# A change to a kernel

A Trainium2 kernel in Tile for eight cores. Each change is traced through the code before it is run; then its result is given, and at the end why.

## The inputs

From the reference program:

~~~python
D_MODEL = 1024
BATCH = 1
SEQ = 512
DEPTH = 1
N_MIXERS = 2
N_META = 16
N_HEADS = 16
HEAD_DIM = D_MODEL // N_HEADS
N_IDX_HEADS = 8
IDX_DIM = 64
TOPK_MAX = 256
Q_BLOCK = 128
REL_BUCKETS = 32
REL_MAX_DIST = 128
CONV_WIDTH = 31
D_FF = -(-8 * D_MODEL // (3 * 256)) * 256
LN_EPS = 1e-5
DEEPNORM_ALPHA = (2 * DEPTH) ** 0.25
DEEPNORM_BETA = (8 * DEPTH) ** -0.25
N_ATTN_LAYERS = (DEPTH + N_MIXERS - 1) // N_MIXERS
N_CONV_LAYERS = DEPTH // N_MIXERS
ATTN_W = N_HEADS * HEAD_DIM
SPLITS = [ATTN_W, 2 * ATTN_W, 3 * ATTN_W,
          3 * ATTN_W + N_IDX_HEADS * IDX_DIM,
          3 * ATTN_W + N_IDX_HEADS * IDX_DIM + IDX_DIM]
IN_W = SPLITS[-1] + N_IDX_HEADS
kernel_name = "hybrid_dsa_conformer_deepnorm"
_drawn_inputs = setup_float32
def setup_float32(seed: int = 0) -> dict:
    key = jax.random.key(0)
    ks = jax.random.split(key, 24)
    nrm = lambda k, shape, s: jax.random.normal(k, shape, jnp.float32) * s
    D = D_MODEL
    col_scale = jnp.ones((IN_W,), jnp.float32).at[2 * ATTN_W:3 * ATTN_W].set(DEEPNORM_BETA)
    return {
        "x": nrm(ks[0], (BATCH, SEQ, D), 1.0),
        "meta_tokens": nrm(ks[1], (N_META, D), 1.0),
        "rel_bias": nrm(ks[2], (REL_BUCKETS, N_HEADS), 0.5),
        "w_in_attn": nrm(ks[3], (N_ATTN_LAYERS, D, IN_W), D ** -0.5) * col_scale,
        "w_o_attn": nrm(ks[4], (N_ATTN_LAYERS, ATTN_W, D), ATTN_W ** -0.5 * DEEPNORM_BETA),
        "w_pw1": nrm(ks[5], (N_CONV_LAYERS, D, 2 * D), D ** -0.5),
        "b_pw1": nrm(ks[6], (N_CONV_LAYERS, 2 * D), 0.02),
        "w_dw": nrm(ks[7], (N_CONV_LAYERS, CONV_WIDTH, D), CONV_WIDTH ** -0.5),
        "b_dw": nrm(ks[8], (N_CONV_LAYERS, D), 0.02),
        "conv_ln_g": 1.0 + nrm(ks[9], (N_CONV_LAYERS, D), 0.02),
        "conv_ln_b": nrm(ks[10], (N_CONV_LAYERS, D), 0.02),
        "w_pw2": nrm(ks[11], (N_CONV_LAYERS, D, D), D ** -0.5 * DEEPNORM_BETA),
        "b_pw2": nrm(ks[12], (N_CONV_LAYERS, D), 0.02),
        "ln1_g": 1.0 + nrm(ks[13], (DEPTH, D), 0.02),
        "ln1_b": nrm(ks[14], (DEPTH, D), 0.02),
        "ffn_w_gate": nrm(ks[15], (DEPTH, D, D_FF), D ** -0.5),
        "ffn_w_up": nrm(ks[16], (DEPTH, D, D_FF), D ** -0.5),
        "ffn_w_down": nrm(ks[17], (DEPTH, D_FF, D), D_FF ** -0.5 * DEEPNORM_BETA),
        "ln2_g": 1.0 + nrm(ks[18], (DEPTH, D), 0.02),
        "ln2_b": nrm(ks[19], (DEPTH, D), 0.02),
    }
def setup_float32(seed=0):
    import zlib
    import numpy as np
    out = dict(_drawn_inputs(seed))
    spreads = {}
    factors = {'rel_bias': 2.711, 'ln1_b': 2.746, 'ln2_g': 2.907, 'ln2_b': 2.842}
    for name, (base, spread) in spreads.items():
        noise = np.random.default_rng([zlib.crc32(name.encode()), seed]).standard_normal(out[name].shape)
        drawn = base * np.exp(spread * noise) if base else spread * noise
        out[name] = __import__('jax').numpy.asarray(drawn.astype(out[name].dtype))
    for name, factor in factors.items():
        out[name] = (out[name] * factor).astype(out[name].dtype)
    return out
def setup_inputs():
    return {k: jnp.asarray(v).astype(jnp.bfloat16) for k, v in setup_float32(0).items()}
~~~

## The kernel

This version passes the check below. Lines that stand in the diff are not repeated here, as marked.

~~~python
import math
import numpy as np
import ml_dtypes
from concourse import mybir
import concourse.bass as bass
BF = mybir.dt.bfloat16
F32 = mybir.dt.float32
A = mybir.AluOpType
AF = mybir.ActivationFunctionType
X = mybir.AxisListType.X
G = [list(range(8))]
ALPHA = 2 ** 0.25
EPS = 1e-5
RND = 11
NEG = -1e30
# ... lines 16 to 22 stand in the diff
def _bucket(d):
    d = np.asarray(d)
    dd = np.maximum(d, 1).astype(np.float32)
    large = 16 + (np.log(dd / np.float32(16)) / np.float32(math.log(8.0)) * np.float32(16)).astype(np.int32)
    large = np.minimum(large, 31)
    return np.where(d < 16, d, large)
def _consts():
# ... lines 30 to 40 stand in the diff
    BS = (i[:, None] % 32 == i[None] % 32).astype(np.float32)
    M4 = (i[:, None] // 32 == np.arange(4)[None]).astype(np.float32)
    cf = np.concatenate([SW, BS, ep, M4], 1).astype(np.float32)
    caus = np.zeros((8, 128, 264), np.float32)
    oh = np.zeros((32, 1040), np.float32)
    u = np.arange(1040)
    oh[_bucket(np.maximum(527 - u, 0)), u] = 1.0
# ... lines 48 to 54 stand in the diff
SYNC = lambda: mybir.DependencyInfo(mybir.DependencyClass.Sync, mybir.DependencyReason.DATA)
def kernel(tc, ins, outs):
    nc = tc.nc
    cb_np, cf_np, caus_np, oh_np = _consts()
    cb_d = nc.inline_tensor(cb_np, "cb")
    cf_d = nc.inline_tensor(cf_np, "cf")
    caus_d = nc.inline_tensor(caus_np, "caus")
    oh_d = nc.inline_tensor(oh_np, "oh")
    W = ins["w_in_attn"][0]
    def after(inst, dep):
        tc.add_manual_dep(inst.ins, dep.ins.name, SYNC(), reason="dma order")
    with tc.sbuf_pool(name="sb", bufs=1) as sb, tc.sbuf_pool(name="wk", bufs=3) as wk, tc.psum_pool(name="ps", bufs=1) as ps, tc.manual_schedule():
        SL = [ps.tile([128, 1024], F32, name="S%d" % i) for i in range(2)]
        TF = ps.tile([128, 512], F32, name="TF")
        TB = TF[:].bitcast(BF)
        OA = ps.tile([128, 512], F32, name="OA")
        O = ps.tile([128, 512], F32, name="OB")
        Z = ps.tile([128, 512], F32, name="Z")
# ... lines 73 to 82 stand in the diff
        nc.sync.dma_start(out=mt[:], in_=ins["meta_tokens"][:, :])
        rb = sb.tile([32, 16], BF, name="rb")
        nc.sync.dma_start(out=rb[:], in_=ins["rel_bias"][:, :])
        wqi = sb.tile([128, 8, 512], BF, name="wqi", tag="qy")
        for i in range(4):
            nc.sync.dma_start(out=wqi[:, 2 * i:2 * i + 2, :], in_=W[256 * i:256 * i + 256, 3072:3584].rearrange("(k p) f -> p k f", p=128))
        oh = sb.tile([32, 1040], BF, name="oh")
        nc.sync.dma_start(out=oh[:], in_=oh_d[:, :])
        pid = nc.sync.partition_id()
        wkv = sb.tile([128, 3, 8, 128], BF, name="wkv")
        WO = (1024, 0, 2048)
# ... lines 94 to 100 stand in the diff
        nc.gpsimd.memset(qib[:], 0.0)
        def warm(n, out, dep=None, w=512):
            for i in range(n):
                m_ = nc.tensor.matmul(out[:, 0:w], fill[:, 0:128], fill[:, 0:w], start=True, stop=True)
                if i == 0 and dep is not None:
                    after(m_, dep)
        warm(4, Z[:])
        xTo = sb.tile([128, 8, 64], BF, name="xTo")
        for k in range(8):
            nc.tensor.transpose(TB[:, 64 * k:64 * k + 64], xo[:, 128 * k:128 * k + 128], ident[0:64, 0:64])
        nc.vector.tensor_copy(xTo[:].rearrange("p a b -> p (a b)"), TB[:, 0:512])
        warm(1, Z[:])
        pko = O[:, 0:64]
        for k in range(8):
            for b in range(2):
                nc.tensor.matmul(pko[64 * b:64 * b + 64, :], wki[:, k, 0:64], xTo[:, k, :], start=(k == 0), stop=(k == 7))
        kio = sb.tile([128, 64], BF, name="kio")
# ... lines 118 to 130 stand in the diff
        mhalf = sb.tile([128, 1], F32, name="mhalf")
# ... lines 132 to 147 stand in the diff
        M4 = cf[:, 280:284]
        warm(1, Z[:])
        pw = O[:, 64:68]
        for k in range(8):
            for b in range(2):
                nc.tensor.matmul(pw[64 * b:64 * b + 64, :], xTo[:, k, :], wki[:, k, 64 + b:72:2], start=(k == 0), stop=(k == 7))
        wi = sb.tile([128, 4], F32, name="wi")
        nc.vector.tensor_copy(wi[:], pw)
        D = sb.tile([128, 4, 64], BF, name="D")
        for j in range(4):
            nc.vector.tensor_scalar(D[:, j, :], I2, wi[:, j:j + 1], None, A.mult)
        mT = sb.tile([128, 8, 16], BF, name="mT")
        for k in range(8):
            nc.tensor.transpose(TB[:, 512 + 16 * k:528 + 16 * k], mt[:, 128 * k:128 * k + 128], ident[0:16, 0:16])
        nc.scalar.copy(mT[:].rearrange("p a b -> p (a b)"), TB[:, 512:640])
        def qi(k):
            for j in range(4):
                nc.tensor.matmul(SL[j // 2][:, 64 * (j % 2):64 * (j % 2) + 64], wqi[:, k, 128 * j:128 * j + 128], xTo[:, k, :], start=(k == 0 and j % 2 == 0), stop=(k == 7), skip_group_check=True)
        for k in range(4):
            qi(k)
        pkm = O[:, 128:144]
        for k in range(8):
            for b in range(2):
                nc.tensor.matmul(pkm[64 * b:64 * b + 64, :], wki[:, k, 0:64], mT[:, k, :], start=(k == 0), stop=(k == 7))
        nc.scalar.copy(kiT[:, 512:528], pkm)
        for k in range(4, 8):
            qi(k)
        for b in range(2):
            nc.vector.tensor_copy(qib[64 * b:64 * b + 64, 0:2, 64 * b:64 * b + 64], SL[0][64 * b:64 * b + 64, 0:128].rearrange("p (j r) -> p j r", j=2))
            nc.scalar.copy(qib[64 * b:64 * b + 64, 2:4, 64 * b:64 * b + 64], SL[1][64 * b:64 * b + 64, 0:128].rearrange("p (j r) -> p j r", j=2))
        vec = sb.tile([16, 1040], BF, name="vec")
        for o_, a, e in ((Z[:], 0, 512), (TF[:], 512, 1024), (O[:, 320:336], 1024, 1040)):
            nc.tensor.matmul(o_[0:16, :], rb[:], oh[:, a:e], start=True, stop=True)
            nc.scalar.copy(vec[:, a:e], o_[0:16, :])
        rl = sb.tile([128, 4, 528], BF, name="rl")
        psc = OA
        LG = [(SL[0][:, 0:512], SL[0][:, 512:528]), (Z[:], O[:, 256:272]), (SL[1][:, 0:512], SL[1][:, 512:528]), (TF[:], O[:, 288:304])]
        def lg(j):
            for o_, a, e in ((LG[j][0], 0, 512), (LG[j][1], 512, 528)):
                nc.tensor.matmul(o_, qib[:, j, :], kiT[:, a:e], start=True, stop=True)
            if j % 2 == 0:
                nc.vector.tensor_scalar(rl[:, j, :], SL[j // 2][:, 0:528], 0.0, None, A.max)
            else:
                nc.scalar.activation(rl[:, j, 0:512], LG[j][0], AF.Relu)
                nc.scalar.activation(rl[:, j, 512:528], LG[j][1], AF.Relu)
        def scm(j):
            for hf in range(2):
                o_ = psc[64 * hf:64 * hf + 64, :]
                nc.tensor.matmul(o_[:, 0:256], D[:, j, :], rl[:, j, hf:512:2], start=(j == 0), stop=(j == 3), skip_group_check=True)
                nc.tensor.matmul(o_[:, 256:264], D[:, j, :], rl[:, j, 512 + hf:528:2], start=False, stop=(j == 3), skip_group_check=True)
        for j in range(4):
            lg(j)
        scm(0)
        scm(1)
        scm(2)
        scm(3)
        sc = sb.tile([128, 264], F32, name="sc")
        nc.vector.tensor_tensor(sc[:], psc[:, 0:264], caus[:], A.add)
        wa = sb.tile([128, 264], F32, name="wa")
        tk = []
        def top(a, e):
            for r in range(a, e):
                cur = sc if r == 0 else wa
                m8 = L[:, 1 + 8 * r:9 + 8 * r]
                if r > 0:
                    nc.vector.match_replace(wa[:], L[:, 8 * r - 7:8 * r + 1], (sc if r == 1 else wa)[:], -3e38)
# ... lines 214 to 228 stand in the diff
        KV = sb.tile([128, 8, 1040], BF, name="KV")
        KVm = sb.tile([16, 8, 128], BF, name="KVm")
        pK = SL[0]
# ... lines 232 to 265 stand in the diff
            if lag == 0:
                return d_
            if len(chain) >= lag:
                after(d_, chain[-lag])
            else:
# ... lines 271 to 282 stand in the diff
        wu = sb.tile([128, 8, 352], BF, name="wu")
        for w_, nm in ((wg, "ffn_w_gate"), (wu, "ffn_w_up")):
            for i in range(2):
                ld(w_[:, 4 * i:4 * i + 4, :], ins[nm][0][512 * i:512 * i + 512, :].rearrange("(k p) f -> p k f", p=128))
        wd = sb.tile([128, 8, 3, 1024], BF, name="wd")
# ... lines 288 to 392 stand in the diff
                self.st = sb.tile([128, 6], F32, name=nm + "st")
                self.s4 = sb.tile([128, 4, 6], F32, name=nm + "s4")
                self.mv = sb.tile([128, 2], F32, name=nm + "mv")
                self.rstd = sb.tile([128, 1], F32, name=nm + "r")
                self.zg = sb.tile([128, 256], F32, name=nm + "zg")
                nc.tensor.matmul(pm, BS, EPT, start=True, stop=False, skip_group_check=True)
            def stats(self):
                nc.vector.bn_stats(self.st[:], self.z)
                nc.vector.tensor_tensor(self.s4[:], M4.unsqueeze(2).broadcast_to([128, 4, 6]), self.st[:].unsqueeze(1).broadcast_to([128, 4, 6]), A.mult)
                nc.tensor.matmul(self.pm, BS, self.s4[:].rearrange("p a b -> p (a b)"), start=False, stop=True, skip_group_check=True)
            def aggr(self):
                nc.vector.bn_aggr(self.mv[:], self.pm)
                nc.gpsimd.tensor_tensor(self.rstd[:], self.mv[:, 1:2], mhalf[:], A.pow)
                nc.vector.scalar_tensor_tensor(self.zg[:], self.z, self.mv[:, 0:1], self.g, A.subtract, A.mult)
            def fin(self):
                nc.vector.scalar_tensor_tensor(self.out, self.zg[:], self.rstd[:], self.b, A.mult, A.add)
        h1 = sb.tile([128, 2, 256], BF, name="h1")
        hTo = sb.tile([128, 2, 8, 32], BF, name="hTo")
        hT = sb.tile([128, 2, 8, 256], BF, name="hT", tag="xh")
# ... lines 412 to 419 stand in the diff
                nc.tensor.transpose(TH[ch][:, 128 * m:128 * m + 128], h1[:, ch, 128 * m:128 * m + 128], ident)
            c_ = nc.vector.tensor_copy(hTo[:, ch].rearrange("p k r -> p (k r)"), TH[ch])
            send(cc_f, ch, hT[:, ch], hTo[:, ch], "R p k f -> S p k (R f)")
            return c_
        def ffn(ch, ft):
            M = 128 if ft < 2 else 96
            t = GU[ch][ft]
            for w_, lo in ((wg, 0), (wu, 256)):
                for kk in range(8):
                    k = 2 * (kk % 4) + kk // 4
                    nc.tensor.matmul(t[0:M, lo:lo + 256], w_[:, k, 128 * ft:128 * ft + M], hT[:, ch, kk, :], start=(kk == 0), stop=(kk == 7), skip_group_check=True)
            sl = wk.tile([128, 256], BF, name="sl")
            nc.scalar.activation(sl[0:M, :], t[0:M, 0:256], AF.Silu)
            nc.vector.scalar_tensor_tensor(hid[0:M, ch, :, 32 * ft:32 * ft + 32], t[0:M, 256:512].rearrange("p (s r) -> p s r", s=8), 1.0 / ALPHA, sl[0:M, :].rearrange("p (s r) -> p s r", s=8), A.mult, A.mult)
        def h_send(i, ch, a, e):
            send(cc_f, i, hA[:, ch, :, a:e], hid[:, ch, :, a:e], "R p S f -> S p R f", "rearrange")
        def down(ch, fts):
            for ft in fts:
                M = 128 if ft < 2 else 96
                for r in range(8):
# ... lines 440 to 456 stand in the diff
                    after(d_, cc_f.triggers[1])
            for r in range(0, 8, 2):
                ld(wd[0:96, r:r + 2, 2, :], wd_in[r:r + 2, 256:352, :].rearrange("r p n -> p r n"), 3)
            for ft in range(3):
                ffn(0, ft)
            h_send(2, 0, 0, 96)
            ffn(1, 0)
            ffn(1, 1)
            h_send(3, 1, 0, 64)
            ffn(1, 2)
            h_send(4, 1, 64, 96)
            for ch in range(2):
                nc.tensor.matmul(pF[ch], ident, h1[:, ch], start=True, stop=False, skip_group_check=True)
            l2 = [LN(pF[ch], lnp["ln2_g"][:], lnp["ln2_b"][:], "l2%d" % ch, GU[0][ch][:, 0:24], y[:, ch]) for ch in range(2)]
            down(0, (0, 1, 2))
            down(1, (0,))
            l2[0].stats()
            down(1, (1, 2))
            l2[0].aggr()
            l2[0].fin()
            send(cc_f, 5, yA[:, 0], y[:, 0], "R p f -> S p R f")
            l2[1].stats()
# ... lines 479 to 485 stand in the diff
                eng.dma_start(out=out_v[ch, :, :, 256 * q:256 * q + 256], in_=yA[32 * q:32 * q + 32, ch])
~~~

## The check

Each version is built for the chip and then run in the instruction-level simulator with its race detector on. The run must end, and the outputs must be finite and agree with the reference within bounds. A version can fail by a data race, a semaphore race, a deadlock, NaN or inf, wrong values, a read of memory that it has not written, or a refusal by the build. The simulator fills memory that was never written with NaN and refuses most reads of bytes that still belong to an earlier tile. Tile gives a tile its slot at its first write; tiles of one tag take their slots in the order in which the code first writes them, while other ready work may be reordered; a deadlock over slots is found when the kernel is built.

## Change 1, to the kernel above

~~~diff
--- before.py
+++ after.py
@@ -16,7 +16,6 @@
 def input_shard_spec():
     C = ("core_a", "core_b", "hbm")
     return {
-        "x": (None, C, None),
         "ffn_w_gate": (None, None, C),
         "ffn_w_up": (None, None, C),
     }
@@ -30,11 +29,9 @@
     bf = ml_dtypes.bfloat16
     i = np.arange(128)
     ident = np.eye(128)
-    J2 = ((i[:, None] // 64 == i[None] // 64) & ((i[:, None] % 64) == 63 - (i[None] % 64))).astype(float)
-    E0 = ((i[:, None] // 64 == 0) & (i[:, None] % 64 == i[None] % 64)).astype(float)
-    E1 = ((i[:, None] // 64 == 1) & (i[:, None] % 64 == i[None] % 64)).astype(float)
+    J4 = ((i[:, None] // 32 == i[None] // 32) & ((i[:, None] % 32) == 31 - (i[None] % 32))).astype(float)
     I2 = (i[:, None] % 64 == np.arange(64)[None]).astype(float)
-    cb = np.concatenate([ident, I2, J2, E0, E1], 1).astype(bf)
+    cb = np.concatenate([ident, I2, J4], 1).astype(bf)
     SW = (i[:, None] == (i[None] + 64) % 128).astype(np.float32)
     ep = np.zeros((128, 24), np.float32)
     ep[:, 2::3] = 128.0 * EPS / ALPHA ** 2 / 4
@@ -48,7 +45,7 @@
     for c in range(8):
         for hf in range(2):
             pos = np.concatenate([16 + hf + 2 * np.arange(256), hf + 2 * np.arange(8)])
-            t = 16 + 64 * c + np.arange(64)
+            t = 16 + 32 * c + np.concatenate([np.arange(32), 256 + np.arange(32)])
             caus[c, hf * 64:hf * 64 + 64] = np.where(pos[None] <= t[:, None], -pos[None] * 1e-24, NEG)
     return cb, cf, caus, oh.astype(bf)
 PE_, DVE_, ACT_ = mybir.EngineType.PE, mybir.EngineType.DVE, mybir.EngineType.Activation
@@ -73,10 +70,12 @@
         def send(cc, i, out, in_, pattern, verb="repeat"):
             inc = cc.remote_dma_broadcast_einops(out, in_, remote_sem=cc.sems[i], **{verb: pattern})
             cc.wait_inc(cc.sems[i], inc, acquire=[out])
-        cb = sb.tile([128, 576], BF, name="cb")
+        cb = sb.tile([128, 320], BF, name="cb")
         nc.sync.dma_start(out=cb[:, 0:192], in_=cb_d[:, 0:192])
         xo = sb.tile([64, 1024], BF, name="xo")
-        nc.sync.dma_start(out=xo[:], in_=ins["x"][0])
+        pida = nc.scalar.partition_id()
+        for ch in range(2):
+            nc.scalar.dma_start(out=xo[32 * ch:32 * ch + 32, :], in_=ins["x"][0, bass.ds(pida * 32 + 256 * ch, 32), :])
         wki = sb.tile([128, 8, 72], BF, name="wki")
         nc.sync.dma_start(out=wki[:], in_=W[:, 3584:3656].rearrange("(k p) f -> p k f", p=128))
         mt = sb.tile([16, 1024], BF, name="mt")
@@ -94,7 +93,7 @@
         nc.sync.dma_start(out=wkv[:, 0], in_=W[:, bass.ds(pid * 128 + WO[0], 128)].rearrange("(k p) f -> p k f", p=128))
         ident = cb[:, 0:128]
         I2 = cb[:, 128:192]
-        J2 = cb[:, 192:320]
+        J4 = cb[:, 192:320]
         fill = sb.tile([128, 512], BF, name="fill")
         nc.gpsimd.memset(fill[:], 0.0)
         qib = sb.tile([128, 4, 128], BF, name="qib")
@@ -118,13 +117,15 @@
         nc.vector.tensor_copy(kio[:], pko)
         kiT = sb.tile([128, 528], BF, name="kiT")
         xT = sb.tile([128, 8, 512], BF, name="xT", tag="xh")
-        with tc.collective(replica_groups=G, shared_outs=[kiT[:, 0:512], xT[:]], sems=2) as cc_a:
-            send(cc_a, 0, kiT[:, 0:512], kio[:], "R p f -> S p (R f)")
-            send(cc_a, 1, xT[:], xTo[:], "R p k f -> S p k (R f)")
-        qb = sb.tile([128, 8, 128], BF, name="qb")
+        with tc.collective(replica_groups=G, shared_outs=[kiT[:, 0:512], xT[:]], sems=3) as cc_a:
+            send(cc_a, 0, kiT[:, 0:512].rearrange("p (c n) -> p c n", c=2), kio[:].rearrange("p (c r) -> p c r", c=2), "R p c f -> S p c (R f)")
+            for ch in range(2):
+                send(cc_a, 1 + ch, xT[:, :, 256 * ch:256 * ch + 256], xTo[:, :, 32 * ch:32 * ch + 32], "R p k f -> S p k (R f)")
+        qb = sb.tile([128, 8, 2, 64], BF, name="qb")
         nc.gpsimd.memset(qb[:], 0.0)
         L = sb.tile([128, 130], F32, name="L")
         nc.gpsimd.memset(L[:, 0:1], 3e38)
+        nc.gpsimd.memset(L[:, 1 + 8 * RND:130], -3e38)
         mn = sb.tile([128, 130], F32, name="mn")
         onesf = sb.tile([128, 1], F32, name="onesf")
         nc.gpsimd.memset(onesf[:], 1.0)
@@ -132,16 +133,12 @@
         nc.gpsimd.memset(mhalf[:], -0.5)
         hid = sb.tile([128, 2, 8, 96], BF, name="hid")
         nc.gpsimd.memset(hid[:, :, :, 64:96], 0.0)
-        pb = []
-        for i in range(3):
-            p_ = sb.tile([128, 640], BF, name="p%d" % i)
-            nc.gpsimd.memset(p_[:, 528:640], 0.0)
-            pb.append(p_)
+        pb = [sb.tile([128, 528], BF, name="p%d" % i) for i in range(3)]
         caus = sb.tile([128, 264], F32, name="caus")
         nc.sync.dma_start(out=caus[:], in_=caus_d[bass.ds(pid, 1), :, :].rearrange("a p f -> (a p) f"))
         cf = sb.tile([128, 284], F32, name="cf")
         nc.sync.dma_start(out=cf[:], in_=cf_d[:, :])
-        nc.sync.dma_start(out=cb[:, 192:576], in_=cb_d[:, 192:576])
+        nc.sync.dma_start(out=cb[:, 192:320], in_=cb_d[:, 192:320])
         SW = cf[:, 0:128]
         BS = cf[:, 128:256]
         EPT = cf[:, 256:280]
@@ -214,15 +211,12 @@
                 tk.append(nc.vector.max(m8, cur[:]))
         top(0, RND)
         bv_d = nc.dram_tensor("bvec", [16, 592], BF)
-        nc.sync.dma_start(out=bv_d[:, :], in_=vec[:, bass.ds(448 - pid * 64, 592)])
+        nc.sync.dma_start(out=bv_d[:, :], in_=vec[:, bass.ds(224 - pid * 32, 592)])
         for i in (1, 2):
             nc.sync.dma_start(out=wkv[:, i], in_=W[:, bass.ds(pid * 128 + WO[i], 128)].rearrange("(k p) f -> p k f", p=128))
-        bias = sb.tile([128, 8, 528], BF, name="bias")
-        for b in range(2):
-            src = bass.AP(bv_d, b * 592, [[1, 64], [2 * 592, 8], [1, 528]])
-            nc.sync.dma_start(out=bias[64 * b:64 * b + 64, :, :], in_=src)
-        Ef = sb.tile([128, 2, 128], F32, name="Ef")
-        nc.scalar.copy(Ef[:].rearrange("p a b -> p (a b)"), cb[:, 320:576])
+        bias = sb.tile([128, 4, 528], BF, name="bias")
+        for h in range(4):
+            nc.sync.dma_start(out=bias[32 * h:32 * h + 32, :, :], in_=bass.AP(bv_d, h * 592, [[1, 32], [4 * 592, 4], [1, 528]]))
         kv = sb.tile([128, 1040], BF, name="kv")
         kvm = sb.tile([16, 128], BF, name="kvm")
         qT = sb.tile([128, 512], BF, name="qT")
@@ -232,34 +226,44 @@
         pQ = SL[1]
         pV = Z
         pVm = O
-        with tc.collective(replica_groups=G, shared_outs=[KV[:], KVm[:], qb[:]], sems=5) as cc_b:
+        with tc.collective(replica_groups=G, shared_outs=[KV[:], KVm[:], qb[:]], sems=7) as cc_b:
             for k in range(8):
                 nc.tensor.matmul(pK[:, 0:512], wkv[:, 0, k, :], xT[:, k, :], start=(k == 0), stop=(k == 7))
             for k in range(8):
                 nc.tensor.matmul(pK[:, 512:528], wkv[:, 0, k, :], mT[:, k, :], start=(k == 0), stop=(k == 7))
-            nc.scalar.copy(kv[:, 0:528], pK[:, 0:528])
+            nc.scalar.copy(kv[:, 16:528], pK[:, 0:512])
+            nc.scalar.copy(kv[:, 0:16], pK[:, 512:528])
             send(cc_b, 0, KV[:, :, 0:528], kv[:, 0:528], "R p f -> S p R f")
             for k in range(8):
                 nc.tensor.matmul(pQ[:, 0:512], wkv[:, 1, k, :], xT[:, k, :], start=(k == 0), stop=(k == 7))
             nc.scalar.mul(qT[:], pQ[:, 0:512], 0.125)
             for b in range(2):
-                send(cc_b, 1 + b, qb[64 * b:64 * b + 64, :, 64 * b:64 * b + 64], qT[64 * b:64 * b + 64, :].rearrange("p (s f) -> p s f", s=8), "R p S f -> S p R f", "rearrange")
+                for ch in range(2):
+                    send(cc_b, 1 + 2 * b + ch, qb[64 * b:64 * b + 64, :, ch, 32 * b:32 * b + 32], qT[64 * b:64 * b + 64, 256 * ch:256 * ch + 256].rearrange("p (s f) -> p s f", s=8), "R p S f -> S p R f", "rearrange")
             for k in range(8):
                 nc.tensor.matmul(pVm[0:16, 0:128], mT[:, k, :], wkv[:, 2, k, :], start=(k == 0), stop=(k == 7))
-            nc.scalar.copy(kvm[:], pVm[0:16, 0:128])
-            send(cc_b, 3, KVm[:], kvm[:], "R p f -> S p R f")
+            nc.scalar.mul(kvm[:], pVm[0:16, 0:128], 1.0 / ALPHA)
+            send(cc_b, 5, KVm[:], kvm[:], "R p f -> S p R f")
             for n in range(4):
                 for k in range(8):
                     nc.tensor.matmul(pV[:, 128 * n:128 * n + 128], xT[:, k, 128 * n:128 * n + 128], wkv[:, 2, k, :], start=(k == 0), stop=(k == 7))
-            nc.scalar.copy(kv[:, 528:1040], pV[:])
-            send(cc_b, 4, KV[:, :, 528:1040], kv[:, 528:1040], "R p f -> S p R f")
-        scf = sb.tile([128, 528], F32, name="scf")
+            nc.scalar.mul(kv[:, 528:1040], pV[:], 1.0 / ALPHA)
+            send(cc_b, 6, KV[:, :, 528:1040], kv[:, 528:1040], "R p f -> S p R f")
+        scf = [sb.tile([128, 272], F32, name="scfa"), sb.tile([128, 528], F32, name="scfb")]
+        def rows(out, ch, hf, src):
+            p = 64 * hf + 32 * ch
+            nc.tensor.matmul(out, BS[p:p + 32, :], src[p:p + 32, :], start=True, stop=True, tile_position=(p, 0))
         for hf in range(2):
-            nc.tensor.matmul(TF[:, hf:512:2], Ef[:, hf, :], sc[:, 0:256], start=True, stop=True)
-            nc.tensor.matmul(OA[:, hf:16:2], Ef[:, hf, :], sc[:, 256:264], start=True, stop=True)
-        nc.scalar.copy(scf[:, 0:512], TF[:])
-        nc.scalar.copy(scf[:, 512:528], OA[:, 0:16])
-        wo = sb.tile([128, 8, 1024], BF, name="wo")
+            rows(TF[:, hf:256:2], 0, hf, sc[:, 0:128])
+            rows(TF[:, 256 + hf:272:2], 0, hf, sc[:, 256:264])
+        for hf in range(2):
+            rows(OA[:, hf:512:2], 1, hf, sc[:, 0:256])
+            rows(O[:, hf:16:2], 1, hf, sc[:, 256:264])
+        nc.scalar.copy(scf[0][:, 16:272], TF[:, 0:256])
+        nc.scalar.copy(scf[0][:, 0:16], TF[:, 256:272])
+        nc.scalar.copy(scf[1][:, 16:528], OA[:])
+        nc.scalar.copy(scf[1][:, 0:16], O[:, 0:16])
+        wo = sb.tile([128, 2, 4, 1024], BF, name="wo")
         chain = []
         def ld(out, in_, lag=3):
             d_ = nc.sync.dma_start(out=out, in_=in_)
@@ -271,12 +275,15 @@
                 after(d_, cc_b.triggers[0])
             chain.append(d_)
             return d_
-        for i in range(4):
-            ld(wo[:, 2 * i:2 * i + 2, :], ins["w_o_attn"][0][256 * i:256 * i + 256, :].rearrange("(k p) f -> p k f", p=128))
+        wo_in = ins["w_o_attn"][0].rearrange("(gp g h d) n -> gp g d h n", gp=2, g=2, h=4)
+        for gp in range(2):
+            for g2 in range(2):
+                ld(wo[64 * g2:64 * g2 + 64, gp], wo_in[gp, g2])
         xres = sb.tile([128, 2, 256], BF, name="xres")
         lnp = {nm: sb.tile([128, 256], BF, name=nm) for nm in ("ln1_g", "ln1_b", "ln2_g", "ln2_b")}
         for ch in range(2):
-            ld(xres[:, ch], bass.AP(ins["x"], 32 * 1024 * ch, [[256, 4], [1024, 32], [1, 256]]), 0)
+            for q in range(4):
+                ld(xres[32 * q:32 * q + 32, ch], ins["x"][0, bass.ds(pid * 32 + 256 * ch, 32), 256 * q:256 * q + 256], 0)
         for nm in lnp:
             ld(lnp[nm][:], bass.AP(ins[nm], 0, [[256, 4], [0, 32], [1, 256]]), 0)
         wg = sb.tile([128, 8, 352], BF, name="wg")
@@ -288,105 +295,100 @@
         wd_in = ins["ffn_w_down"][0].rearrange("(r f) n -> r f n", r=8)
         for r in range(4):
             ld(wd[:, r, 0:2, :], wd_in[r, 0:256, :].rearrange("(t p) n -> p t n", p=128))
-        oT = sb.tile([128, 8, 64], BF, name="oT")
+        on = sb.tile([128, 2, 4, 64], BF, name="on")
+        oT = sb.tile([128, 2, 2, 128], BF, name="oT")
         sm = sb.tile([128, 8], F32, name="sm")
         rs = sb.tile([128, 8], F32, name="rs")
         nb = sb.tile([128, 2, 528], F32, name="nb")
         nm = sb.tile([128, 8], F32, name="nm")
         pT = sb.tile([128, 2, 640], BF, name="pT")
-        msk = sb.tile([128, 528], BF, name="msk")
-        def qk(j):
-            s = SL[j % 2]
-            s1, s2 = s[:, 0:512], s[:, 512:528]
-            nc.tensor.matmul(s1, qb[:, j, :], KV[:, j, 0:512], start=True, stop=False)
-            nc.tensor.matmul(s2, qb[:, j, :], KV[:, j, 512:528], start=True, stop=False)
-            nc.tensor.matmul(s1, J2, bias[:, j, 16:528], start=False, stop=True)
-            nc.tensor.matmul(s2, J2, bias[:, j, 0:16], start=False, stop=True)
-        def ttr(j):
-            nc.vector.tensor_tensor_reduce(nb[:, j % 2, :], SL[j % 2][:, 0:528], msk[:], -1.0, 3e38, A.add, A.min, nm[:, j:j + 1])
-        def ex(j):
-            nc.scalar.activation(pb[j % 3][:, 0:528], nb[:, j % 2, :], AF.Exp, bias=nm[:, j:j + 1], scale=-1.0, accum_out=sm[:, j:j + 1])
-        def nrm(j):
-            nc.vector.reciprocal(rs[:, j:j + 1], sm[:, j:j + 1])
-            nc.vector.tensor_scalar(pb[j % 3][:, 0:528], pb[j % 3][:, 0:528], rs[:, j:j + 1], 1.0 / ALPHA, A.mult, A.mult)
-        def tr(j):
-            for n in range(5):
-                nc.tensor.transpose(TB[:, 128 * n:128 * n + 128], pb[j % 3][:, 128 * n:128 * n + 128], ident)
-        def ev(j, eng):
-            if eng == 0:
-                nc.scalar.copy(pT[:, j % 2, :], TB[:, 0:640])
-            else:
-                nc.vector.tensor_copy(pT[:, j % 2, :], TB[:, 0:640])
-        def av(j):
-            pt = pT[:, j % 2, :]
-            pO, c = (OA, 64 * j) if j < 6 else (O, 64 * (j - 6))
-            for n in range(5):
-                for b in range(2):
-                    o_ = pO[64 * b:64 * b + 64, c:c + 64]
-                    if n < 4:
-                        nc.tensor.matmul(o_, KV[:, j, 528 + 128 * n + 64 * b:528 + 128 * n + 64 * b + 64], pt[:, 128 * n + 64 * b:128 * n + 64 * b + 64], start=(n == 0), stop=False)
-                    else:
-                        nc.tensor.matmul(o_, KVm[:, j, 64 * b:64 * b + 64], pt[0:16, 512 + 64 * b:576 + 64 * b], start=False, stop=True)
-        pZ = (Z[:, 0:256], SL[0][:, 512:768])
-        def wom(a, e, ch):
-            for j in range(a, e):
-                for q in range(4):
-                    nc.tensor.matmul(pZ[ch][32 * q:32 * q + 32, :], oT[:, j, 32 * ch:32 * ch + 32], wo[:, j, 256 * q:256 * q + 256], start=False, stop=(j == 7), skip_group_check=True)
+        msk = [sb.tile([128, 272], BF, name="mska"), sb.tile([128, 528], BF, name="mskb")]
+        S = [SL[0], SL[1], Z, SL[0], SL[1], SL[0], SL[1], SL[0]]
+        NK = [272] * 4 + [528] * 4
+        pOc = (OA, O)
+        pZ = (Z[:, 256:512], OA[:, 0:256])
+        TO = (Z[:, 0:128].bitcast(BF), OA[:, 256:384].bitcast(BF))
+        def qk(i):
+            ch, g, s_ = i // 4, i % 4, S[i]
+            for a, e in ((0, min(512, NK[i])), (512, NK[i])):
+                if e > a:
+                    o_ = 256 - 256 * ch
+                    nc.tensor.matmul(s_[:, a:e], J4, bias[:, g, o_ + a:o_ + e], start=True, stop=False, skip_group_check=True)
+                    for hh in range(2):
+                        nc.tensor.matmul(s_[64 * hh:64 * hh + 64, a:e], qb[:, 2 * g + hh, ch, :], KV[:, 2 * g + hh, a:e], start=False, stop=True, skip_group_check=True)
+        def ttr(i):
+            n = NK[i]
+            nc.vector.tensor_tensor_reduce(nb[:, i % 2, 0:n], S[i][:, 0:n], msk[i // 4][:], -1.0, 3e38, A.add, A.min, nm[:, i:i + 1])
+        def ex(i):
+            n = NK[i]
+            nc.scalar.activation(pb[i % 3][:, 0:n], nb[:, i % 2, 0:n], AF.Exp, bias=nm[:, i:i + 1], scale=-1.0, accum_out=sm[:, i:i + 1])
+        def tr(i):
+            nt = 2 + 2 * (i // 4)
+            for n in range(nt):
+                nc.tensor.transpose(TB[:, 128 * n:128 * n + 128], pb[i % 3][:, 16 + 128 * n:144 + 128 * n], ident)
+            nc.tensor.transpose(TB[0:16, 128 * nt:128 * nt + 128], pb[i % 3][:, 0:16], ident)
+        def ev(i):
+            w_ = 384 + 256 * (i // 4)
+            nc.scalar.copy(pT[:, i % 2, 0:w_], TB[:, 0:w_])
+        def av(i):
+            ch, g = i // 4, i % 4
+            nt = 2 + 2 * ch
+            for n in range(nt + 1):
+                K = 128 if n < nt else 16
+                for h in range(4):
+                    hp, b = 2 * g + h // 2, h % 2
+                    v_ = KV[:, hp, 528 + 128 * n + 64 * b:592 + 128 * n + 64 * b] if n < nt else KVm[:, hp, 64 * b:64 * b + 64]
+                    nc.tensor.matmul(pOc[ch][32 * h:32 * h + 32, 64 * g:64 * g + 64], pT[0:K, i % 2, 128 * n + 32 * h:128 * n + 32 * h + 32], v_, start=(n == 0), stop=(n == nt), skip_group_check=True)
+        def oev(a, e):
+            ch = a // 4
+            nc.vector.reciprocal(rs[:, a:e], sm[:, a:e])
+            nc.vector.tensor_tensor(on[:, ch, a % 4:a % 4 + e - a, :], pOc[ch][:, 64 * (a % 4):64 * (a % 4 + e - a)].rearrange("p (g d) -> p g d", d=64), rs[:, a:e].unsqueeze(2).broadcast_to([128, e - a, 64]), A.mult)
+        def otr(ch, a, e):
+            for gp in range(a, e):
+                nc.tensor.transpose(TO[ch][:, 128 * gp:128 * gp + 128], on[:, ch, 2 * gp:2 * gp + 2, :].rearrange("p g d -> p (g d)"), ident)
+            nc.scalar.copy(oT[:, ch, a:e, :].rearrange("p g r -> p (g r)"), TO[ch][:, 128 * a:128 * e])
+        def wom(ch, a, e):
+            if a == 0:
+                nc.tensor.matmul(pZ[ch], ident, xres[:, ch], start=True, stop=False, skip_group_check=True)
+            for gp in range(a, e):
+                for h in range(4):
+                    for q in range(4):
+                        nc.tensor.matmul(pZ[ch][32 * q:32 * q + 32, :], oT[:, ch, gp, 32 * h:32 * h + 32], wo[:, gp, h, 256 * q:256 * q + 256], start=False, stop=(gp == 1 and h == 3), skip_group_check=True)
         pL = O
-        tau = sb.tile([128, 1], F32, name="tau")
+        tau = sb.tile([128, 2], F32, name="tau")
         fl = sb.tile([128, 1], F32, name="fl")
         fi = sb.tile([1, 1], mybir.dt.int32, name="fi")
-        def thr(n):
+        def lists(ch, n):
+            rows(pL[:, 0:n + 1], ch, 0, L[:, 0:n + 1])
+            rows(pL[:, 130:131 + n], ch, 1, L[:, 0:n + 1])
+        def thr(ch, n):
             lo = 128 - n
-            nc.vector.tensor_tensor(mn[:, lo:n + 1], L[:, lo:n + 1], pL[:, lo:n + 1][:, ::-1], A.min)
-            nc.vector.tensor_reduce(tau[:], mn[:, lo:n + 1], X, A.max)
-            nc.vector.tensor_scalar(tau[:], tau[:], -1e29, None, A.max)
+            t = tau[:, ch:ch + 1]
+            nc.vector.tensor_copy(mn[:, lo:n + 1], pL[:, 130 + lo:131 + n][:, ::-1])
+            nc.vector.tensor_tensor(mn[:, lo:n + 1], pL[:, lo:n + 1], mn[:, lo:n + 1], A.min)
+            nc.vector.tensor_reduce(t, mn[:, lo:n + 1], X, A.max)
+            nc.vector.tensor_scalar(t, t, -1e29, None, A.max)
+        def mask(ch):
+            nc.vector.tensor_scalar(msk[ch][:], scf[ch][:], tau[:, ch:ch + 1], NEG, A.is_lt, A.mult)
         NT = 8 * RND
         warm(3, Z[:])
-        nc.tensor.matmul(pL[:, 0:NT + 1], SW, L[:, 0:NT + 1], start=True, stop=True)
-        nc.vector.tensor_tensor(fl[:], L[:, NT:NT + 1], pL[:, 128 - NT:129 - NT], A.is_gt)
+        nc.tensor.matmul(pL[:, 300:301], SW, L[:, 128 - NT:129 - NT], start=True, stop=True)
+        lists(0, NT)
+        nc.vector.tensor_tensor(fl[:], L[:, NT:NT + 1], pL[:, 300:301], A.is_gt)
         nc.tensor.matmul(TF[0:1, 0:1], fl[:], onesf[:], start=True, stop=True)
-        for j in range(2):
-            qk(j)
-        thr(NT)
+        qk(0)
+        qk(1)
+        thr(0, NT)
         nc.vector.tensor_copy(fi[:], TF[0:1, 0:1])
-        nc.vector.tensor_scalar(msk[:], scf[:], tau[:], NEG, A.is_lt, A.mult)
+        mask(0)
         more = nc.values_load(fi[0:1, 0:1], engines=(PE_, DVE_), min_val=0, max_val=128)
         with tc.If(more > 0):
             top(RND, 16)
-            nc.tensor.matmul(pL[:, 0:129], SW, L[:, 0:129], start=True, stop=True)
-            thr(128)
-            nc.vector.tensor_scalar(msk[:], scf[:], tau[:], NEG, A.is_lt, A.mult)
-        warm(5, Z[:])
-        ttr(0)
-        ex(0)
-        ttr(1)
-        ex(1)
-        qk(2)
-        nrm(0)
-        for j in range(8):
-            tr(j)
-            ev(j, 0 if j < 6 else 1)
-            if j + 3 < 8:
-                qk(j + 3)
-            if j + 2 < 8:
-                ttr(j + 2)
-                ex(j + 2)
-            if j + 1 < 8:
-                nrm(j + 1)
-            if j > 0:
-                av(j - 1)
-            if j == 6:
-                nc.tensor.matmul(pZ[0], ident, xres[:, 0], start=True, stop=False, skip_group_check=True)
-                nc.scalar.copy(oT[:, 0:6, :].rearrange("p a b -> p (a b)"), OA[:, 0:384])
-            if j == 7:
-                wom(0, 6, 0)
-        av(7)
-        nc.tensor.matmul(pZ[1], ident, xres[:, 1], start=True, stop=False, skip_group_check=True)
-        wom(0, 6, 1)
-        nc.vector.tensor_copy(oT[:, 6:8, :].rearrange("p a b -> p (a b)"), O[:, 0:128])
-        wom(6, 8, 0)
-        wom(6, 8, 1)
+            lists(0, 128)
+            thr(0, 128)
+            mask(0)
+        warm(3, Z[:])
+        lists(1, 128)
         class LN:
             def __init__(self, z, g, b, nm, pm, out):
                 self.z, self.g, self.b, self.pm, self.out = z, g, b, pm, out
@@ -412,8 +414,8 @@
         hA = sb.tile([128, 2, 8, 96], BF, name="hA")
         y = sb.tile([128, 2, 256], BF, name="y")
         yA = sb.tile([128, 2, 8, 256], BF, name="yA", tag="qy")
-        GU = [[SL[1][:, 0:512], OA[:], SL[1][:, 512:1024]], [SL[0][:, 0:512], TF[:], SL[0][:, 512:1024]]]
-        TH = (SL[0][:, 0:128].bitcast(BF), TF[:, 0:128].bitcast(BF))
+        GU = [[SL[1][:, 0:512], SL[0][:, 0:512], SL[1][:, 512:1024]], [SL[0][:, 512:1024], OA[:], TF[:]]]
+        TH = (Z[:, 0:128].bitcast(BF), TF[:, 0:128].bitcast(BF))
         pF = (O[:, 0:256], Z[:, 0:256])
         def h_out(ch):
             for m in range(2):
@@ -440,17 +442,50 @@
                     for q in range(4):
                         nc.tensor.matmul(pF[ch][32 * q:32 * q + 32, :], hA[0:M, ch, r, 32 * ft:32 * ft + 32], wd[0:M, r, ft, 256 * q:256 * q + 256], start=False, stop=(r == 7 and ft == 2), skip_group_check=True)
         with tc.collective(replica_groups=G, shared_outs=[hT[:], hA[:], yA[:]], sems=7) as cc_f:
-            l1 = [LN(pZ[ch], lnp["ln1_g"][:], lnp["ln1_b"][:], "l1%d" % ch, O[:, 256 + 32 * ch:280 + 32 * ch], h1[:, ch]) for ch in range(2)]
-            l1[0].stats()
-            l1[1].stats()
-            warm(6, SL[1][:, 0:512])
-            l1[0].aggr()
-            l1[0].fin()
-            h_out(0)
-            l1[1].aggr()
-            l1[1].fin()
+            ttr(0)
+            ex(0)
+            ttr(1)
+            ex(1)
+            qk(2)
+            for i in range(8):
+                tr(i)
+                ev(i)
+                if i + 3 < 8:
+                    qk(i + 3)
+                if i == 0:
+                    thr(1, 128)
+                if i + 2 < 8:
+                    ttr(i + 2)
+                    ex(i + 2)
+                if i == 0:
+                    mask(1)
+                if i == 5:
+                    otr(0, 0, 2)
+                if i > 0:
+                    av(i - 1)
+                if i == 4:
+                    oev(0, 4)
+                if i == 5:
+                    wom(0, 0, 2)
+                    l1a = LN(pZ[0], lnp["ln1_g"][:], lnp["ln1_b"][:], "l10", Z[:, 128:152], h1[:, 0])
+                if i == 6:
+                    l1a.stats()
+                    l1a.aggr()
+                    l1a.fin()
+                    oev(4, 6)
+                if i == 7:
+                    otr(1, 0, 1)
+                    h_out(0)
+                    wom(1, 0, 1)
+            av(7)
+            oev(6, 8)
+            l1b = LN(pZ[1], lnp["ln1_g"][:], lnp["ln1_b"][:], "l11", O[:, 300:324], h1[:, 1])
+            otr(1, 1, 2)
+            wom(1, 1, 2)
+            l1b.stats()
+            l1b.aggr()
+            l1b.fin()
             cp = h_out(1)
-            warm(8, SL[1][:, 0:512], cp)
             for r in range(4, 8):
                 d_ = ld(wd[:, r, 0:2, :], wd_in[r, 0:256, :].rearrange("(t p) n -> p t n", p=128))
                 if r == 4:
@@ -479,7 +514,7 @@
             l2[1].aggr()
             l2[1].fin()
             send(cc_f, 6, yA[:, 1], y[:, 1], "R p f -> S p R f")
-        out_v = outs[0][0].rearrange("(R c r) f -> c r R f", R=8, c=2)
+        out_v = outs[0][0].rearrange("(c R r) f -> c r R f", R=8, c=2)
         for ch in range(2):
             for q in range(4):
                 eng = nc.scalar if ch == 1 and q % 2 else nc.sync
~~~

### Trace

1. Hunks in order.
 - `input_shard_spec`: `x` is no longer sharded.
 - `_consts`: `J4` replaces `J2`, `E0` and `E1`; `cb` is 320 wide; `caus` rows become 32c+0..31 and 256+32c+0..31.
 - Loads: `xo` comes in two scalar-queue DMAs.
 - `cc_a`: three semaphores, chunked sends. `qb` is [128,8,2,64]. `L` gets a tail memset. `pb` loses its zero pad.
 - `bias` is [128,4,528] in four DMAs; `Ef` goes.
 - `cc_b`: seven semaphores, meta keys first, V scaled by 1/ALPHA.
 - `rows` selects 32 partitions with `tile_position`; `scf` and `msk` become pairs.
 - `wo`, `xres`: new layouts.
 - Attention: eight (chunk, group) steps over SL, Z, TF, OA, O; new `oev`, `otr`, `wom`, `lists`.
 - `GU`, `TH`, the `cc_f` body and `out_v` are rearranged.

2. Do rows keep one order? `xo[32*ch+r]` holds row 32·pid+256·ch+r. `xT` column 256·ch+32·R+f is then row 256·ch+32·R+f, the natural order. The `kiT` send "R p c f -> S p c (R f)" gives the same. `out_v` with "(c R r)" and `xres` use that row too. The caus partition 64·hf+32·ch+r equals the xTo column. Consistent.

3. Does the bias slice match? `vec[u]` is the bucket of 527-u. The slice starts at 224-32c, so core 0 reads 224..815 and core 7 reads 0..591, inside 1040. Row r' and column v give distance 303-r'-v+32c; J4 turns r' into 31-r, giving 272+r+32c-v. With `o_ = 256 - 256 * ch`, chunk 0 gets 16+32c+r-k and chunk 1 gets 272+32c+r-k, the query position minus the key position. The largest bv index is 31+527=558, below 592.

4. Heads: `s_[64 * hh:64 * hh + 64]` receives pair 2g+hh with 32b+r inside, so partition 32h+r is head 4g+h. `av` uses hp=2g+h//2 and b=h%2, the same head. "(gp g h d)" gives 8gp+4g2+h; `oT` partition 64·g2+d and column 32h+r agree with `wo[64*g2+d, gp, h]`. Chunk 0 positions reach 271, so `NK` of 272 drops only masked keys.

5. Threshold: `lists(1, 128)` reads L[:, 0:129]. `top(0, RND)` writes columns 1..88, and `nc.gpsimd.memset(L[:, 1 + 8 * RND:130], -3e38)` writes 89..129. With `more` zero, L[88] is not above the partner's L[40], so an extra candidate beyond 88 cannot raise the maximum. `thr` copies one PSUM list to SBUF first, so each VectorE instruction takes one PSUM tensor. That holds.

6. `rows`: for hf=0 the operand starts at partition 0, for hf=1 at 64, and both write TF with `tile_position=(p, 0)`; `lists` does the same in O. The Trainium skill's PSUM page says matmuls of different row tiles must not access one bank at the same time, and that software must keep them apart. Nothing printed separates them except issue order. This is a bank-conflict risk (32-row tiles at 0 and 64, then 32 and 96). Whether the detector models concurrency within TensorE is not shown, so it stays possible, not certain.

7. `tr`/`ev` without the pad: at i=0, nt=2. The last transpose is `TB[0:16, 256:384]`, yet `ev` copies `TB[:, 0:384]`. Partitions 16..127 of those columns hold TF fp32 columns 128..191, written by `rows`. They are written bytes, not virgin ones, but fp32 low halves read as bf16 can be NaN patterns. Where do they go? `av` uses `pT[0:K, ...]` with K=16 for that tile, so none reaches an output. A stale-bits NaN on the way is possible; it cannot reach a result through these lines.

8. PSUM for chunk 0: `qk(2)` uses Z[:, 0:272], consumed by `ttr(2)` in trip 0. In trip 5, `otr(0, 0, 2)` puts both transposes in Z[:, 0:128] before `wom(0, 0, 2)` opens Z[:, 256:512]. All of gp 0 and 1 accumulate with no other TensorE write into Z between. The `l1a` start matmul at Z[:, 128:152] comes after the group ends, so clearing bits costs nothing. `h_out(0)` comes after `l1a.fin()` has read z. Closed for chunk 0.

9. Chunk 1 follows another order. `pZ[1]` is OA[:, 0:256] and `TO[1]` is `OA[:, 256:384].bitcast(BF)`: one tile of 512 fp32, one 2 KiB bank. Sequence on TensorE:
 - i=7: `otr(1, 0, 1)` transposes into OA fp32 columns 256..319.
 - `wom(1, 0, 1)`: the identity matmul of `xres[:, 1]` with start=True, then gp=0, h=0..3, q=0..3 with start=False. OA[:, 0:256] holds residual plus half the heads, and the group is still open.
 - `av(7)` writes O; `l1b` starts in O.
 - `otr(1, 1, 2)`: gp=1 transposes `on` (bf16) into OA fp32 columns 320..383, over all four quadrants.
 - `wom(1, 1, 2)`: a is 1, so no identity matmul; every matmul has start=False.

10. Does the gp=1 transpose disturb the open group, its columns being disjoint? The PSUM page states that a transpose of 1- or 2-byte elements clears the bank's has-written bits as a first matmul does, whatever its flag; the zero region is the whole bank in the written quadrants. So bits over OA[:, 0:256] become clear while data stay. The first gp=1 matmul for each q (h=0) meets clear bits in quadrant q and overwrites; h=1..3 add to that. The residual x and groups 0 and 1 are gone from `pZ[1]`. TensorE order and the `oT` dependency fix this sequence: gp=1 needs `oev(6, 8)`, which follows `av(7)`.

11. Effect: `l1b` normalises only half the attention output, without the residual, for rows 256+32c+r. `h1[:, 1]`, the FFN and y for half the rows follow, all finite. Nothing later restores the sum; `l1b.stats()` reads `pZ[1]` directly.

12. Remaining places. `GU[1][1]` is OA, reused after l1b has read it; `TH[1]` and `GU[1][2]` share TF in order. `pF` sits in O and Z after their readers. SBUF shrinks through `bias`, `pb`, `cb` and `Ef`. No new cyclic wait appears.

13. Weighing. The cleared bits in OA hold on every schedule and lose a residual of order one, far beyond tolerance. The row-tile bank conflict of step 6 and the stale NaN patterns of step 7 come earlier in time, but the conflict depends on what the detector models. The forecast is a finished run with wrong values in the second half of the rows.

Verdict before the run: it gives wrong values (chance of passing: 14 in 100).

### Result

The version failed with a data race.

~~~text
concourse.bass_interp.WorkerRaceCondition: Worker process crashed during simulation: 1 (exit code 1), 2 (exit code 1), 3 (exit code 1), 4 (exit code 1), 5 (exit code 1), 6 (exit code 1), 7 (exit code 1), 8 (exit code 1)
Worker 1 raised bass_rust.PsumBankConflict: PSUM bank conflict (core 0): PE WRITE(TF_107) and the earlier PE WRITE(TF_107) both use PSUM bank 4, partitions 0-31, and nothing orders them: the earlier instruction is PE instruction #388 and engine PE is only synchronized with PE instructions through #258. PSUM collision: two Tensor Engine matmuls from different row tiles (stationary operands at SBUF partitions 0 and 64, tiling mode 32x128) write the same PSUM bank quadrant (partitions 0-127 and 0-127) without ordering. The PE array runs different row tiles of one tiling mode concurrently; on trn2 [cut]
Prior Instruction I-453 :  PE Matmult out=[dt.float32@TF_107_set+256:[[512, 128], [2, 8]]] in=[dt.float32@sc_328_set+256:[[264, 32], [1, 8]], dt.float32@cf_200_set+128:[[284, 32], [1, 128]]] start_tensor_calc=True stop_tensor_calc=True tile_size=(32, 128) tile_position=(0, 0)  layer=timed_kernel
Current Instruction I-454 :  PE Matmult out=[dt.float32@TF_107_set+1:[[512, 128], [2, 128]]] in=[dt.float32@sc_328_set+16896:[[264, 32], [1, 128]], dt.float32@cf_200_set+18304:[[284, 32], [1, 128]]] start_tensor_calc=True stop_tensor_calc=True tile_size=(32, 128) tile_position=(64, 0)  layer=timed_kernel
Prior Instruction Traceback:
File "kernel.py", line 258, in kernel
rows(TF[:, 256 + hf:272:2], 0, hf, sc[:, 256:264])
File "kernel.py", line 255, in rows
nc.tensor.matmul(out, BS[p:p + 32, :], src[p:p + 32, :], start=True, stop=True, tile_position=(p, 0))
~~~

## Trying a fix

Step 6 found it: I-453 (`TF` +256, row tile 0) and I-454 (`TF` +1, row tile 64) share bank 4; `lists` repeats the slip in `O`. Selection must contract over all 128 rows. Step 10's `OA` bit clearing, hidden behind this stop, needs `TO[1]` in a closed bank.

~~~diff
--- before.py
+++ after.py
@@ -251,7 +251,8 @@
             send(cc_b, 6, KV[:, :, 528:1040], kv[:, 528:1040], "R p f -> S p R f")
         scf = [sb.tile([128, 272], F32, name="scfa"), sb.tile([128, 528], F32, name="scfb")]
+        E4 = sb.tile([128, 4, 128], F32, name="E4")
+        nc.vector.tensor_tensor(E4[:], BS.unsqueeze(1).broadcast_to([128, 4, 128]), M4.unsqueeze(2).broadcast_to([128, 4, 128]), A.mult)
         def rows(out, ch, hf, src):
-            p = 64 * hf + 32 * ch
-            nc.tensor.matmul(out, BS[p:p + 32, :], src[p:p + 32, :], start=True, stop=True, tile_position=(p, 0))
+            nc.tensor.matmul(out, E4[:, 2 * hf + ch, :], src, start=True, stop=True)
         for hf in range(2):
             rows(TF[:, hf:256:2], 0, hf, sc[:, 0:128])
@@ -308,5 +309,5 @@
         pOc = (OA, O)
         pZ = (Z[:, 256:512], OA[:, 0:256])
-        TO = (Z[:, 0:128].bitcast(BF), OA[:, 256:384].bitcast(BF))
+        TO = (Z[:, 0:128].bitcast(BF), Z[:, 256:384].bitcast(BF))
         def qk(i):
             ch, g, s_ = i // 4, i % 4, S[i]
~~~

`E4` zeroes every row outside block 2*hf+ch, so `rows` selects the same values with no partial row tile; `sc` and `L` are finite. It costs 2048 bytes per partition, less than the change freed. `Z[:, 256:384]` is free once `l1a` has read `pZ[0]`, and no group in `Z` is then open. Left over are the stale bits that `ev` copies and chunk ordering in parts not yet run. Chance of passing: 66 in 100.

The patched version produced NaN or inf.

~~~text
concourse.bass_interp.WorkerFailure: Worker process crashed during simulation: 4 (exit code 1), 5 (exit code 1), 6 (exit code 1), 7 (exit code 1), 8 (exit code 1)
Worker 4 raised bass_rust.NonfiniteError: TF_107 has 24 nan elements, 0.029296875%
(The other workers' errors are in this exception's `raised`, and on stderr.)
~~~

### A second try, on top of the first

The run shows the first fault gone; another that it hid now shows, which step 7 located but left as harmless. 24 of the elements read are 0.029296875%, so the read has 81920 = 128 * 640 elements: a chunk 1 `ev`, with `w_` = 384 + 256. Its last transpose fills only `TB[0:16, 512:640]`. Partitions 16 to 127 there hold fp32 left in `TF` columns 256 to 319, such as `rows` put in 256 to 271; halves read as bf16 can be NaN. The change cut the padded last transpose but kept the full-height copy. Chunk 0 has the same slip at `TB[:, 256:384]`. That `av` reads just 16 partitions does not help, as the copy itself is refused. The copy must name only what was transposed, which needs no pad restored.

~~~diff
--- before.py
+++ after.py
@@ -330,6 +330,7 @@
             nc.tensor.transpose(TB[0:16, 128 * nt:128 * nt + 128], pb[i % 3][:, 0:16], ident)
         def ev(i):
-            w_ = 384 + 256 * (i // 4)
+            w_ = 256 + 256 * (i // 4)
             nc.scalar.copy(pT[:, i % 2, 0:w_], TB[:, 0:w_])
+            nc.scalar.copy(pT[0:16, i % 2, w_:w_ + 128], TB[0:16, w_:w_ + 128])
         def av(i):
             ch, g = i // 4, i % 4
~~~

Full tiles are copied from 128 partitions and the meta tile from 16, exactly what `tr` writes and `av` reads, in both chunks. No slot or space is added, only eight small copies on the same engine. The other PSUM reads name written rows, `oev`, `otr`, `thr` and the `scf` copies among them. The remaining risk is the second half of the run, where the moved `TO[1]` and the `cc_f` exchanges have not been shown to work. Chance of passing: 79 in 100.

The patched version passed the check.

The run confirms the full-height `rows` and the split `ev`: neither earlier message returns and all values agree. The patched version was not run on a chip. It cures the collision. The split `ev` changes no result: `av` never read the stale elements, so that hunk only satisfies the check's refusal of the copy. The first try said that selection "must contract over all 128 rows"; that is one cure, and separate banks or a wait between the row tiles would also keep the writes apart. No run tested the move of `TO[1]` alone, so that hunk is not proven necessary. The patch gives up the 32-row tiles of `rows`; calls through the helper, `lists` included, are mended with it.

## Why change 1 failed

The rule that decides the first run goes by bank and quadrant, not by column: different row tiles of one tiling mode may run at once, so two of them must not write one bank quadrant unordered. It stands in the message and on the Trainium skill's PSUM page. Before the change `Ef` selected over all 128 partitions, so these matmuls were one row tile, which TensorE completes in program order.

The collision is real on a chip too: that page measured error 1004 from four columns per matmul, and these have 128 and 8.

The second run shows another rule: the simulator refuses a copy whose source holds a NaN, even where no later line uses the copied element. The zero pad `p_[:, 528:640]` protected these lines before. The last transpose then filled all 128 partitions of its `TB` columns, so the full-height copy read finite values.

The trace in hindsight. Step 6 found the exact pair and quoted `tile_position=(p, 0)`, then left it "possible, not certain" because the detector's model was unseen. Step 13 ranked the `OA` fault above it. That demotion was the error. The PSUM page gives the rule as a measured collision, the check names a race detector, and the hf=0 and hf=1 calls stand next to each other in straight-line code with no wait. It is met before the first `qk`. The same pattern recurs in `OA` and `O` with row tiles at 32 and 96, and in `lists`.

Step 7 found the second fault that a run reported. It asked only whether a NaN could reach an output, and rightly answered no, but the run stopped at the read of `TF` itself.

Step 8 names `l1a.fin()` as a reader of z. The last reader is `aggr`; `fin` reads `zg`. `h_out(0)` still follows both. Step 13 forecast a finished run, and the run ended at the collision.

Steps 9 to 11 named a further fault: `otr(1, 1, 2)` transposing bf16 into `OA` clears the has-written bits of the open `pZ[1]` group. The PSUM page supports it, but no run shows it: the first ended earlier, and the later ones already had `TO[1]` at `Z[:, 256:384].bitcast(BF)`, where it stays in the patched version.

To carry over. When a change gives matmuls operands at different start partitions with fewer than 128 rows, list the PSUM bank and quadrants each writes. Two row tiles of one tiling mode need separate banks, or an explicit order where they meet in one bank quadrant, even when their columns are disjoint and they are issued one after the other. When it shortens what a transpose writes, shorten the copy that reads it too, or see that the rest holds finite values, even if the extra elements are never used.
